# A change to a kernel

A Trainium2 kernel in raw Bass. Each change is traced through the code before it is run; then its result is given, and at the end why.

## The inputs

From the reference program:

~~~python
D_MODEL = 1024
BATCH = 1
SEQ = 256
DEPTH = 1
EPS = 1e-6
D_FF = 2816
MLA_HEADS = 8
MLA_Q_RANK = 384
MLA_KV_RANK = 256
MLA_NOPE = 64
MLA_ROPE = 32
MLA_V = 64
MLA_THETA = 10000.0
MLA_WIDTH = MLA_HEADS * MLA_V
DIL_HEADS = 8
DIL_HEAD_DIM = 64
DIL_PATTERNS = ((128, 1), (512, 4), (2048, 16))
DIL_WIDTH = DIL_HEADS * DIL_HEAD_DIM
ROPE_THETA = 500000.0
ROPE_DIM = DIL_HEAD_DIM // 4
N_BRANCH = 2
Q_BLOCK = 128
NEG = -1e30
IN_SPLITS = (MLA_Q_RANK, MLA_KV_RANK, MLA_ROPE, DIL_WIDTH, DIL_WIDTH, DIL_WIDTH, N_BRANCH * D_MODEL)
IN_DIM = int(sum(IN_SPLITS))
GRID_W = 64
CTX_LEN = 256
CONV_W = 3
M_HEADS = 4
M_HEAD_DIM = 128
M_WIDTH = M_HEADS * M_HEAD_DIM
M_CHUNK = 64
A_HEADS = 4
A_SUB_DIM = 64
A_V_DIM = 2 * A_SUB_DIM
A_WIDTH = A_HEADS * A_V_DIM
ROPE_BASE = 10000.0
ROPE_FREQS = A_SUB_DIM // 4
S_HEADS = 8
S_HEAD_DIM = 64
S_WIDTH = S_HEADS * S_HEAD_DIM
S_GROUPS = 2
S_STATE = 128
S_CHUNK = 64
S_CONV_DIM = S_WIDTH + 2 * S_GROUPS * S_STATE
N_BRANCH_2 = 3
def setup_inputs(seed=0):
    out = dict(first_inputs(seed))
    for name, value in second_inputs(seed + 1).items():
        if name != "x":
            out[name + "_2"] = value
    return out
def setup_inputs(seed=0):
    import zlib
    import numpy as np
    out = dict(_drawn_inputs(seed))
    spreads = {}
    factors = {'ffn2_post_g': 3.69,
     'b_mod_2': 3.35,
     'norm1_g_2': 6.407,
     'norm2_g_2': 5.452,
     'm_conv_w_2': 3.408,
     'm_conv_b_2': 200.0,
     'm_igate_b_2': 200.0,
     'm_fgate_b_2': 2.906,
     'm_norm_g_2': 21.651,
     'a_qnorm_g_2': 8.0,
     'a_knorm_g_2': 8.0,
     'a_lambda_2': 8.0,
     'a_subln_g_2': 22.159,
     's_conv_b_2': 25.104,
     's_d_2': 200.0,
     's_norm_g_2': 8.0}
    for name, (base, spread) in spreads.items():
        noise = np.random.default_rng([zlib.crc32(name.encode()), seed]).standard_normal(out[name].shape)
        drawn = base * np.exp(spread * noise) if base else spread * noise
        out[name] = __import__('jax').numpy.asarray(drawn.astype(out[name].dtype))
    for name, factor in factors.items():
        out[name] = (out[name] * factor).astype(out[name].dtype)
    return out
~~~

## The kernel

This version passes the check below. Parts that the changes do not touch are left out, as marked.

~~~python
from contextlib import ExitStack
import numpy as np
import concourse.bass as bass
from concourse import mybir
F32 = mybir.dt.float32
F32R = mybir.dt.float32r
I32 = mybir.dt.int32
ALU = mybir.AluOpType
ACT = mybir.ActivationFunctionType
AX_X = mybir.AxisListType.X
P = 128
T = 256
TT = 2 * T
# ... lines 14 to 16 left out
FC = FF // P
TILE = 1024
RING = 6
EPS = 1e-6
NEG = -1e30
HEADS = 8
Q_RANK, KV_RANK, NOPE, ROPE_D = 384, 256, 64, 32
SCALE_MLA = float(NOPE + ROPE_D) ** -0.5
# ... lines 25 to 72 left out
AT = {(m, n): t for t, (m, _, n) in enumerate(ORDER)}
# ... lines 74 to 78 left out
    return at, n
VEC, NVEC = columns([
    ("ffn1_pre", 8), ("ffn1_post", 8), ("mix_pre", 8), ("mix_post", 8), ("ffn2_pre", 8), ("ffn2_post", 8),
    ("bgate", 16), ("q_norm", 3), ("kv_norm", 2), ("norm1", 8), ("norm2", 8), ("bmod", 48),
    ("mconv", 24), ("mconv_b", 8), ("mnorm", 4), ("aqn", 1), ("akn", 1), ("subln", 1),
    ("sconv", 24), ("sconv_b", 8), ("sskip", 4), ("snorm", 4), ("fconv", 3 * 2 * FC),
# ... lines 85 to 91 stand in the diff
def table_constants():
    c = np.zeros((P, NCST), np.float32)
    put = lambda name, a: c.__setitem__((slice(0, a.shape[0]), slice(CST[name], CST[name] + a.shape[1])), a)
    put("ident", np.eye(P, dtype=np.float32))
    r = np.zeros((P, ROPE_D), np.float32)
    half = ROPE_D // 2
    for m in range(half):
        r[64 + m + half, m] = -1.0
        r[64 + m, m + half] = 1.0
    put("rot_mla", r)
    r = np.zeros((P, P), np.float32)
# ... lines 103 to 106 left out
    put("rot_dil", r)
    r = np.zeros((P, P), np.float32)
# ... lines 109 to 116 left out
    place = np.stack([t // grid_w, t % grid_w]).astype(np.float32)
    p = np.arange(P)
    ang = place[(p % 64) // 32][:, :] * inv[p % 16][:, None]
    put("cos_att", np.cos(ang).astype(np.float32))
    put("sin_att", np.sin(ang).astype(np.float32))
    f = np.zeros((P, 2), np.float32)
# ... lines 123 to 127 left out
    put("freq", f)
# ... lines 129 to 131 left out
    bias = np.where(count > 0, np.log(np.maximum(count, 1.0)), NEG).astype(np.float32)
    put("dil_bias", bias.reshape(2, P, T).transpose(1, 0, 2).reshape(P, 2 * T))
    s = np.ones((P, 1), np.float32)
    s[0:64] = -1.0
    put("sign", s)
    m = np.ones((P, T), np.float32)
# ... lines 138 to 149 stand in the diff
    return c
def regions(names, start=0):
    at, n = {}, start
    for name, width in names:
        at[name] = (n, width)
        n += width
    return at, n
MEM, END_COMMON = regions([
    ("ring", RING * TILE), ("h", DC * T), ("u", DC * TT), ("vec", NVEC), ("cst", NCST),
    ("hidden", 2 * T), ("silu", 2 * T), ("root", T), ("inv", T), ("ones", P), ("small", 448), ("modc", 96),
    ("scratch", 4096), ("gates", 24 * T)])
SPLIT_AT = MEM["gates"][0]
# ... lines 162 to 165 left out
ARENA_2, END_2 = regions([
# ... lines 167 to 169 left out
ATT, _ = regions([("aq", 1024), ("ak", 2048), ("av", 2048), ("after_av", 16), ("mo", 1024), ("ya", 1024)],
# ... lines 171 to 207 left out
NORM_AT = {name: i for i, name in enumerate(NORMS)}
# ... lines 209 to 211 left out
SQ_BASE = {name: sum(SQUARES.get(m, 4) for m in NORMS[:i]) for i, name in enumerate(NORMS)}
SCALED = ["ffn1_pre", "mix_pre", "ffn2_pre", "norm2"]
POSTS = ["ffn1_post", "mix_post", "ffn2_post"]
FFNS = ["1", "2", "3"]
BANKED = ([f"cq{n}" for n in range(3)] + [f"ckv{n}" for n in range(2)]
          + [f"dq{n}" for n in range(4)] + ["kr"] + [f"dk{n}" for n in range(4)]
          + ["rdq0", "rdq1", "rdk0", "rdk1"] + [f"uk{n}" for n in range(4)] + [f"uq{n}" for n in range(4)]
          + [f"ruq{n}" for n in range(4)] + ["rkr"] + [f"g1_{n}" for n in range(16)]
          + [f"m1_{n}" for n in range(8)]
# ... lines 221 to 229 stand in the diff
    "ish", "krow", "rq", "kb0", "kb1", "kb2", "kb3", "raq0", "raq1", "rak0", "rak1"]
SMALL.sort(key=lambda n: BANK_AT[n])
SMALL_AT = {name: i for i, name in enumerate(SMALL)}
CONV = ([("mk", n, 4 + n) for n in range(4)] + [("mq", n, n) for n in range(4)]
        + [("sx", n, n) for n in range(4)] + [("sb", n, 4 + n) for n in range(2)]
        + [("sc", n, 6 + n) for n in range(2)])
def tile_of(name):
    for m in ("g1_", "g2_"):
# ... lines 238 to 246 left out
def two_blocks(nc, dram):
    with ExitStack() as ctx:
        start = -(-nc.sbuf_base // 32) * 32
        low = ctx.enter_context(nc.sbuf_tensor("low", [P, SPLIT_AT], F32))
        high = ctx.enter_context(nc.sbuf_tensor("high", [P, END_ALL - SPLIT_AT], F32))
        parts = nc.alloc_sbuf_tensor_at("parts", [P, END_PARTS], F32R, offset=start + 4 * SPLIT_AT)
        psum = ctx.enter_context(nc.psum_tensor("psum", [P, 8, 512], F32))
        sems = {}
        def S(name):
            if name not in sems:
                sems[name] = ctx.enter_context(nc.semaphore(name))
            return sems[name]
        def place(at, width):
            if at < SPLIT_AT:
                return low[:, at:at + width]
            return high[:, at - SPLIT_AT:at - SPLIT_AT + width]
# ... lines 263 to 274 left out
        u2 = view(MEM, "u", DC)
        vec = view(MEM, "vec")
        cst = view(MEM, "cst")
# ... lines 278 to 280 left out
        silu = view(MEM, "silu", 2)
# ... lines 282 to 287 left out
        branch_uppers = nc.alloc_sbuf_tensor_at("branch_uppers", [P, 6 * TILE], F32R, offset=start + 4 * (ARENA_2["xdt"][0] - 6 * TILE))
        branch_parts = nc.alloc_sbuf_tensor_at("branch_parts", [P, 6 * 4 * T], F32R,
                                               offset=start + 4 * ARENA_2["xdt"][0])
        bp = branch_parts[:, :].rearrange("p (b x c t) -> p b x c t", b=3, x=2, c=4)
# ... lines 292 to 322 left out
        rq = small[:, 120:136]
# ... lines 324 to 327 left out
        eps = small[:, 440:441]
        row_exp = small[:, 441:442]
        ident = cst[:, CST["ident"]:CST["ident"] + P]
        def c(name, width, a=0, b=P):
            return cst[a:b, CST[name]:CST[name] + width]
        def v(name, i=0, a=0, b=P):
            return vec[a:b, VEC[name] + i:VEC[name] + i + 1]
# ... lines 335 to 354 left out
        mst, ym = A2("mst", 6), A2("ym", 4)
        sx, sB, sC, sz, ys = A2("sx", 4), A2("sB", 2), A2("sC", 2), A2("sz", 4), A2("ys", 4)
        x_tokens = place(ARENA_2["xdt"][0], 2048).rearrange("p (s f) -> p s f", s=4)
        both_ways = [place(at, 1024).rearrange("p (s t) -> p s t", s=4)
                     for at in (ARENA_2["xdt"][0] + 2048, ARENA_2["xdt"][0] + 3072,
                                ARENA_2["mk"][0], ARENA_2["mk"][0] + 1024)]
        sg = place(ARENA_2["sg"][0], 2048).rearrange("p (g s t) -> p g s t", g=2, s=4)
# ... lines 362 to 364 left out
        aq, ak, av, ya = (view(ATT, n, 4) for n in ("aq", "ak", "av", "ya"))
        raw, z, sp, da, bsum, mrow, r0 = (view(ROWS, n) for n in ("raw", "z", "sp", "da", "b", "m", "r0"))
        colr = view(ROWS, "colr", 4)
        sc0 = MEM["scratch"][0]
        arg = low[:, sc0:sc0 + 2048].rearrange("p (x s t) -> p x s t", x=2, s=4)
        wgt = low[:, sc0 + 2048:sc0 + 4096].rearrange("p (x s t) -> p x s t", x=2, s=4)
        prob2 = low[:, sc0:sc0 + 2048].rearrange("p (x b k) -> p x b k", x=2, b=2)
# ... lines 372 to 380 stand in the diff
        cg, ca = (place(ARENA_2["sz"][0] + n * TT, TT).rearrange("p (a b) -> p a b", a=2)
                  for n in range(2))
        def bank_free(eng, name):
            i = BANK_AT[name]
            if i >= 2:
                eng.wait_ge(S(f"bank{i % 2}_read"), i // 2)
        def product_ready(eng, name):
            if name in SMALL_AT:
                eng.wait_ge(S("small_products"), SMALL_AT[name] + 1)
            else:
                eng.wait_ge(S("tiles_used"), tile_of(name) + 1)
        def evacuated(eng, *names):
            for name in names:
                i = BANK_AT[name]
                eng.wait_ge(S(f"bank{i % 2}_read"), i // 2 + 1)
        def bank(name):
            return psum[:, PJ[BANK_AT[name] % 2], :]
        def read_done(name):
            return S(f"bank{BANK_AT[name] % 2}_read")
# ... lines 400 to 413 left out
        def _(sp_):
# ... lines 415 to 420 left out
            with sp_.Fori(1, NT // RING) as i:
                for s in range(RING):
                    sp_.wait_ge(S("tiles_used"), (i - 1) * RING + s + 1)
                    sp_.dma_start(ring[:, s, :], dram["stream"][bass.ds(i * RING + s, 1)].rearrange("a p n -> (a p) n"))\
                       .then_inc(S(f"slot{s}_loaded"), 16)
            for t in range(NT // RING * RING, NT):
                sp_.wait_ge(S("tiles_used"), t - RING + 1)
# ... lines 428 to 433 left out
        def _(pe):
            def tile_wait(t, more=0):
                pe.wait_ge(S(f"slot{t % RING}_loaded"), more * 16 + 16 * (t // RING + 1))
                return ring[:, t % RING, :]
            def cols(t, out, rhs, more=0, chunk_ready=lambda k: None):
                w = tile_wait(t, more)
# ... lines 440 to 442 left out
                mm.then_inc(S("tiles_used"), 1)
# ... lines 444 to 446 left out
            def split_cols(t, out, hi, lo, chunk_ready=lambda k: None):
# ... lines 448 to 451 left out
                mm.then_inc(S("tiles_used"), 1)
# ... lines 453 to 465 left out
            def split_wide(name, toks, hi, lo, banks):
                for kk in range(4):
# ... lines 468 to 475 left out
                    mm.then_inc(S("tiles_used"), 1)
# ... lines 477 to 505 left out
            def ffn(k):
                base = FC * k
                def gate_up(par, t, more=0, hid=None):
                    if hid is not None:
                        pe.wait_ge(S("hidden_ready"), hid)
                    for a in range(2):
# ... lines 512 to 523 left out
                        mm.then_inc(S("tiles_used"), 1)
# ... lines 525 to 532 left out
                                mm.then_inc(S("tiles_used"), 1)
# ... lines 534 to 542 left out
                    mm.then_inc(S("tiles_used"), 1)
# ... lines 544 to 577 left out
            def wide(name, toks, lhs, banks):
                for kk in range(4):
                    w = tile_wait(AT[(name, kk)])
                    for n in range(toks):
                        for j in range(2):
                            mm = pe.matmul(psum[:, banks[n], :], lhs(2 * kk + j, n), w[:, j * 512:(j + 1) * 512],
                                           start=kk + j == 0, stop=kk + j == 4)
                    mm.then_inc(S("tiles_used"), 1)
# ... lines 586 to 596 left out
            def project(name, out=None, rhs=u1k, **kw):
                bank_free(pe, name)
                cols(tile_of(name), bank(name)[:, 0:T] if out is None else out, rhs, **kw)
# ... lines 600 to 643 left out
                mm.then_inc(S("tiles_used" if n == 3 else "small_products"), 1)
# ... lines 645 to 649 left out
            mm.then_inc(S("tiles_used"), 1)
# ... lines 651 to 732 left out
                        mm.then_inc(S("tiles_used"), 1)
# ... lines 734 to 759 left out
                    mm.then_inc(S("tiles_used"), 1)
# ... lines 761 to 775 left out
            both = lambda k: u2[:, k, :]
            lat = lambda k: u2[:, k, T:TT]
# ... lines 778 to 786 left out
            pe.matmul(bank("ish")[0:64, :], ident[:, 16:80], raw[:, :], start=True, stop=True)\
              .then_inc(S("small_products"), 1)
# ... lines 789 to 836 left out
            def m_rows(hd):
                if hd:
                    pe.wait_ge(S("m_args"), 2 * hd)
                for d in range(2):
                    own = slice(32 * d, 32 * d + 32)
# ... lines 842 to 866 left out
            def s_rows(hd):
# ... lines 868 to 871 left out
                else:
                    pe.wait_ge(S("s_args"), 2 * (hd - 1))
                for d in range(2):
                    own = slice(64 + 32 * d, 96 + 32 * d)
# ... lines 876 to 879 left out
            def s_sum_pair(n):
                if n:
                    pe.wait_ge(S("s_out"), 2 * n)
# ... lines 883 to 905 left out
            for n in range(4):
                project(f"g2_{8 + 2 * n}", None, lat)
                s_rows(2 * n + 1)
                project(f"g2_{9 + 2 * n}", None, lat)
# ... lines 910 to 912 left out
            def memory_turn():
                pe.wait_ge(S("s_args"), 16)
# ... lines 915 to 918 left out
                                          m_heads[:, k, hd, :], ident)
                mm.then_inc(S("m_turned"), 1)
            def space_sums():
                pe.wait_ge(S("branch_squares"), 1)
                for f in range(4):
# ... lines 924 to 975 stand in the diff
                    mm = pe.matmul(psum[:, (0 if i % 2 == 0 else 6) + b, :], aq[64 * b:64 * b + 64, hd, j * P:(j + 1) * P],
                                   ak[64 * b:64 * b + 64, hd, :], start=True, stop=True)
                mm.then_inc(S("a_scores"), 1)
            def a_turn(i):
                pe.wait_ge(S("a_probs"), i + 1)
# ... lines 981 to 985 left out
            def a_values(i):
# ... lines 987 to 989 left out
                for s in range(4):
                    mm = pe.matmul(psum[:, 3, 0:P], av[:, s, i // 2 * P:(i // 2 + 1) * P], probt2[:, i % 2, s, :],
# ... lines 992 to 999 left out
            def spread_head(hd):
                pe.wait_ge(S("head_inverses"), 2 if hd == 3 else 1)
                out = head_spread(hd)
                for j in range(2):
                    mm = pe.matmul(out[:, j * P:(j + 1) * P],
                                   head_inverses[:, 2 * hd + j:2 * hd + j + 1].broadcast_to([P, P]), ident,
# ... lines 1006 to 1011 stand in the diff
                if i < 7:
                    project(f"g2_{17 + i}", None, lat)
                a_turn(i)
                if i:
                    a_values(i - 1)
# ... lines 1017 to 1020 left out
            def branch(m, pair, a):
# ... lines 1022 to 1026 left out
                for k in range(4):
                    pe.wait_ge(S("branch_parts"), (1, 3 + k, 2)[s])
                    mm = split_product(branch_bank(pair, m, a), w, slice((4 * a + k) * P, (4 * a + k + 1) * P),
                                       (bp[:, s, 0, k], bp[:, s, 1, k]), k == 0, k == 3)
                if a:
                    mm.then_inc(S("tiles_used"), 1)
# ... lines 1033 to 1046 left out
            pe.wait_ge(S("branches"), 9)
# ... lines 1048 to 1053 left out
            def out_chunks(n, first, last, start):
# ... lines 1055 to 1059 left out
                if last == DC:
                    mm.then_inc(S("tiles_used"), 1)
# ... lines 1062 to 1076 left out
        def _(act):
# ... lines 1078 to 1082 left out
            def square_pair(k, src, scale=1.0, to=sq):
                act.activation(to[:, 2 * k:2 * k + 2, :], src, ACT.Square, scale=scale).then_inc(S("squares"), 1)
            def square_chunk(n, src, scale=1.0, to=sq):
                act.activation(to[:, n, :], src, ACT.Square, scale=scale).then_inc(S("squares"), 1)
            def take_root(name, features):
                i = NORM_AT[name]
                act.wait_ge(S("sums"), i + 1)
                act.activation(roots[:, 2 * i:2 * i + 2], psum[:, SUMS, 2 * i:2 * i + 2], ACT.Sqrt,
                               scale=1.0 / features, bias=eps).then_inc(S("roots"), 2)
            def take_root_deferred(name):
# ... lines 1093 to 1095 left out
                if pre != "mix_pre":
                    act.wait_ge(S("sums"), i + 1)
                    act.activation(roots[:, 2 * i:2 * i + 2], psum[:, SUMS, 2 * i:2 * i + 2], ACT.Sqrt,
                                   scale=1.0 / features).then_inc(S("roots"), 2)
# ... lines 1100 to 1102 left out
                for j in range(2):
                    act.activation(roots[:, 2 * i + j:2 * i + j + 1], psum[:, SUMS, 2 * i + j:2 * i + j + 1], ACT.Sqrt,
                                   scale=1.0 / features, bias=eps_rows[:, e + j:e + j + 1]).then_inc(S("roots"), 1)
            def copy_inverse(name, dst):
                act.wait_ge(S("spread"), NORM_AT[name] + 1)
                act.activation(dst, half_bank(SUMS, 1), ACT.Copy).then_inc(S("inv_copied"), 1)
            def input_upper(k, n, g):
                act.activation(u_hi[:, n, :], h[:, n, :], ACT.Identity, scale=v(g, n)).then_inc(S("input_upper"), 1)
# ... lines 1111 to 1113 left out
            def upper(k, j, more=0):
                t = AT[(f"gate{FFNS[k]}", 0)] + j
                act.wait_ge(S(f"slot{t % RING}_loaded"), more * 16 + 16 * (t // RING + 1))
                if k or j >= RING or not isinstance(more, int):
                    act.wait_ge(S("tiles_used"), more * RING + (t - RING + 1))
# ... lines 1119 to 1147 left out
            def ffn(k, beside=lambda i: None, tail=lambda par: None):
                base = FC * k
                def gate(par, f, reuse, more=None):
                    act.wait_ge(S("gates_scaled"), f + (base + 1))
                    act.activation(silu[:, par, :], silu[:, par, :], ACT.Silu).then_inc(S("silus"), 1)
                feed_forward(k, gate, beside, tail)
            def ffn_conv():
                base = 2 * FC
                def gate(par, f, reuse, more):
                    used = AT[("up3", f)] + 1 if isinstance(f, int) else more * RING + (AT[("up3", 2 + par)] + 1)
                    act.wait_ge(S("tiles_used"), used)
                    act.wait_ge(S("hidden_ready"), f + (base - 1))
                    for s, dst in enumerate((cg, ca)):
                        act.activation(dst[:, par, :], half_bank(PJ[par], s), ACT.Identity,
                                       scale=vec[:, bass.ds(f + (VEC["fconv"] + FC * (2 + s)), 1)])\
# ... lines 1163 to 1170 left out
                act.wait_ge(S("tiles_used"), max([t - RING] + last[-1:]) + 1)
# ... lines 1172 to 1179 left out
            def copy_bank(name, dst, src=None, func=ACT.Copy, **kw):
                product_ready(act, name)
                act.activation(dst, bank(name)[:, 0:T] if src is None else src, func, **kw).then_inc(read_done(name), 1)
# ... lines 1183 to 1221 left out
                        act.wait_ge(S("tiles_used"), AT[(f"down{FFNS[k]}", FC - 1)] + 1)
# ... lines 1223 to 1273 left out
            act.wait_ge(S("tiles_used"), AT[("dv", 3)] + 1)
            for n in range(2):
                act.activation(vd[:, n, :], psum[:, n, :], ACT.Identity,
                               scale=inverses[:, 2 * NORM_AT["mix_pre"] + n:2 * NORM_AT["mix_pre"] + n + 1])\
# ... lines 1278 to 1283 left out
            act.wait_ge(S("tiles_used"), AT[("uv", 0)] + 1)
# ... lines 1285 to 1291 left out
            def exps(k):
# ... lines 1293 to 1296 left out
                for j in range(2):
                    src = sbias[:, k % 2, j, :] if k < 8 else psum[:, k % 2, j * T:(j + 1) * T]
                    act.activation(prob[:, k % 2, j, :], src, ACT.Exp, bias=negmax[:, x + j:x + j + 1],
                                   scale=1.0 if k < 8 else SCALE_MLA, accum_out=den[:, x + j:x + j + 1])\
# ... lines 1301 to 1310 left out
            for k in range(16):
                evacuated(act, f"g1_{k}")
                act.activation(gates[:, k, :], rt[:, k % 2 * T:(k % 2 + 1) * T], ACT.Tanh, scale=0.5,
                               bias=bhalf[:, k:k + 1]).then_inc(S("g1_done"), 1)
# ... lines 1315 to 1328 left out
                    act.wait_ge(S("tiles_used"), AT[("out1", n - 2)] + 1)
# ... lines 1330 to 1335 left out
            act.wait_ge(S("tiles_used"), AT[("out1", 6)] + 1)
            square_chunk(6, out_acc[6], 0.5)
            uppers(1, 3, 4)
            act.wait_ge(S("tiles_used"), AT[("out1", 7)] + 1)
# ... lines 1340 to 1351 left out
            def shift_ctx(i):
                act.wait_ge(S("prescaled"), i + 1)
                act.activation(p2_hi_ctx[:, bass.ds(i, 1), :], u2[:, bass.ds(i, 1), 0:T], ACT.Identity,
                               bias=modc[:, bass.ds(i, 1), 1:2]).then_inc(S("input_uppers"), 1)
# ... lines 1356 to 1380 left out
            def conv(i, between=None):
# ... lines 1382 to 1388 left out
                act.activation(dst, src, ACT.Identity, scale=v(table, 8 + wt)).then_inc(S("conv_center2"), 1)
                evacuated(act, name)
                act.activation(dst, dst, ACT.Silu, bias=v(table + "_b", wt)).then_inc(S("conv_done"), 1)
# ... lines 1392 to 1397 left out
            act.activation(sp, sp, ACT.Ln, bias=1.0).then_inc(S("rows_log"), 1)
# ... lines 1399 to 1402 left out
            act.wait_ge(S("tiles_used"), AT[("mv", 3)] + 1)
# ... lines 1404 to 1413 left out
            act.activation(t0, psum[:, 0, :], ACT.Copy).then_inc(S("cols_copied"), 1)
            act.wait_ge(S("cols_turned"), 3)
            act.activation(m_floor, psum[:, 3, 0:P], ACT.Copy).then_inc(S("cols_copied"), 1)
            for n in range(4):
                copy_bank(f"sz{n}", sz[:, n, :], None, ACT.Silu)
                act.wait_ge(S("x_turned"), n + 1)
                act.activation(x_tokens[:, n, :], psum[:, 3 if n % 2 else 0, :], ACT.Copy).then_inc(S("x_copied"), 1)
            def m_scores(hd):
# ... lines 1422 to 1424 left out
                act.activation(mst[:, 0:4, :], psum[:, 2:4, :], ACT.Copy, scale=SCALE_M).then_inc(S("m_scores_part"), 1)
                act.activation(mst[:, 4:6, :], psum[:, 2, :], ACT.Copy, scale=SCALE_M).then_inc(S("m_scores_copied"), 1)
# ... lines 1427 to 1440 left out
            for i in range(8):
# ... lines 1442 to 1446 left out
                if i >= 6:
                    act.wait_ge(S("sg_ready"), i - 5)
                    act.activation(sg[:, i - 6], psum[:, 2:4, :], ACT.Copy).then_inc(S("sg_copied"), 1)
# ... lines 1450 to 1459 left out
            def s_out(hd):
                r = slice(64 * (hd % 2), 64 * (hd % 2) + 64)
                act.wait_ge(S("s_sums"), hd // 2 * 2 + 2)
                act.activation(ys[r, hd // 2, :], psum[r, 6 + hd % 2, 0:T], ACT.Copy).then_inc(S("s_out"), 1)
            s_exps(0)
            for hd in range(8):
                copy_bank(f"g2_{8 + hd}", gates[:, 8 + hd, :], None, ACT.Tanh, scale=0.5)
# ... lines 1467 to 1469 left out
                    m_squares(3)
                elif hd % 2 == 0:
                    s_out(hd - 2)
                    s_out(hd - 1)
            s_out(6)
# ... lines 1475 to 1506 stand in the diff
                if i >= 2:
                    act.wait_ge(S("a_turned"), i - 1)
                x = 2 * (i % 2)
                for b in range(2):
                    act.activation(prob2[:, i % 2, b, :], psum[:, (0 if i % 2 == 0 else 6) + b, :], ACT.Exp,
                                   bias=negmax[:, x + b:x + b + 1], scale=rq[:, 2 * i + b:2 * i + b + 1],
                                   accum_out=den[:, x + b:x + b + 1]).then_inc(S("a_exps"), 1)
            def head_squares(hd):
                act.wait_ge(S("a_out"), 2 * hd + 2)
                act.activation(sq_heads[:, hd, :], ya[:, hd, :], ACT.Square).then_inc(S("branch_squares"), 1)
            a_exps(0)
            for i in range(8):
                if i < 7:
                    copy_bank(f"g2_{17 + i}", gates[:, 17 + i, :], None, ACT.Tanh, scale=0.5)
# ... lines 1521 to 1527 left out
                act.activation(probt2[:, i % 2], psum[:, 2, :], ACT.Copy).then_inc(S("a_turned_copied"), 1)
# ... lines 1529 to 1533 left out
            def head_root(first, last, count):
                act.wait_ge(S("head_sums"), count)
                act.activation(head_roots[:, 2 * first:2 * last], psum[:, 1 if first == 3 else 0, 2 * first:2 * last],
                               ACT.Sqrt, scale=1.0 / 128, bias=eps).then_inc(S("head_roots"), 1)
            def head_upper(hd):
                act.wait_ge(S("branches"), 6 + hd)
                act.activation(bp[:, 1, 0, hd], ya[:, hd, :], ACT.Copy).then_inc(S("branch_uppers"), 1)
# ... lines 1541 to 1579 left out
        def _(dve):
# ... lines 1581 to 1623 left out
            def lower(k, j, more=0):
                t = AT[(f"gate{FFNS[k]}", 0)] + j
                dve.wait_ge(S("upper_ready"), more * RING + (3 * FC * k + j + 1))
                dve.tensor_tensor(ring_lo[:, j % RING, :], ring[:, t % RING, :], ring_hi[:, j % RING, :],
                                  ALU.subtract).then_inc(S("lower_ready"), 1)
            def lower_hidden(par, count):
                dve.wait_ge(S("hidden_upper"), count + 1)
                dve.tensor_tensor(hidden_lo[:, par, :], hidden[:, par, :], hidden_hi[:, par, :],
                                  ALU.subtract).then_inc(S("hidden_split"), 1)
            def lower_input(k, n, g):
                dve.wait_ge(S("input_upper"), DC * k + n + 1)
                dve.scalar_tensor_tensor(out=u_lo[:, n, :], in0=h[:, n, :], scalar=v(g, n), in1=u_hi[:, n, :],
                                         op0=ALU.mult, op1=ALU.subtract).then_inc(S("input_split"), 1)
# ... lines 1637 to 1677 left out
                    dve.wait_ge(S("tiles_used"), gate_done + 1)
# ... lines 1679 to 1758 left out
                    link(dve.tensor_scalar(ang[:, n, s, :], posf, c("freq", 2)[:, n:n + 1], None, ALU.mult))
# ... lines 1760 to 1773 left out
            def rotate(x, rows, name, sin, cos, t, heads, done):
                product_ready(dve, name)
                width = heads * T
                rot = bank(name)[rows, 0:width].rearrange("p (a b) -> p a b", a=heads)
                wide_ = lambda a: a.unsqueeze(1).broadcast_to([rows.stop - rows.start, heads, T])
                tt = t[rows, 0:width].rearrange("p (a b) -> p a b", a=heads)
                dve.tensor_tensor(tt, rot, wide_(sin), ALU.mult).then_inc(read_done(name), 1)
                link(dve.tensor_tensor(x, x, wide_(cos), ALU.mult))
                evacuated(dve, name)
                dve.tensor_tensor(x, x, tt, ALU.add).then_inc(S(done), 1)
            product_ready(dve, "kr")
            dve.tensor_tensor(kr[64:96, :], bank("kr")[64:96, 0:T], inv_mix[64:96, :], ALU.mult).then_inc(read_done("kr"), 1)
            all_rows, mla_rows = slice(0, P), slice(64, 96)
# ... lines 1787 to 1926 left out
            dve.tensor_scalar(z, raw, c("sign", 1), row_bias, ALU.mult, ALU.add).then_inc(S("rows_z"), 1)
# ... lines 1928 to 1954 left out
            dve.scalar_tensor_tensor(out=r0[0:64, :], in0=bank("ish")[0:64, :], scalar=v("row_ibias", 0, 0, 64),
                                     in1=bsum[0:64, :], op0=ALU.add, op1=ALU.subtract).then_inc(read_done("ish"), 1)
# ... lines 1957 to 1963 left out
            link(dve.tensor_tensor_scan(rowl[64:96, :], c("reset", T, 64, 96), da[64:96, T:TT], 0.0, ALU.mult, ALU.add))
            link(dve.tensor_tensor_scan(rowl[96:P, ::-1], c("reset", T, 96, P)[:, ::-1], da[96:P, 0:T][:, ::-1], 0.0,
                                        ALU.mult, ALU.add))
# ... lines 1967 to 1988 left out
            dve.wait_ge(S("tiles_used"), AT[("sz", 3)] + 1)
# ... lines 1990 to 2035 left out
            def s_args(hd):
                dve.wait_ge(S("s_rows"), hd + 1)
                dve.wait_ge(S("cols_shifted"), 2)
                for d in range(2):
# ... lines 2040 to 2045 left out
                    dve.tensor_tensor(arg[:, d].rearrange("p s (j t) -> p s j t", j=4),
                                      row.unsqueeze(1).broadcast_to([P, 4, 4, CHUNK]),
                                      col.broadcast_to([P, 4, 4, CHUNK]), ALU.add).then_inc(S("s_args"), 1)
# ... lines 2049 to 2070 left out
            for hd in range(8):
                if hd < 7:
                    s_args(hd + 1)
                s_weights(hd)
            dve.wait_ge(S("s_out"), 8)
            for f in range(4):
                link(dve.scalar_tensor_tensor(out=ys[:, f, :], in0=sx[:, f, T:TT], scalar=v("sskip", f), in1=ys[:, f, :],
                                              op0=ALU.mult, op1=ALU.add))
            dve.tensor_tensor(ys, ys, sz, ALU.mult).then_inc(S("ys_done"), 1)
# ... lines 2080 to 2083 left out
               .then_inc(S("m_scaled"), 1)
            dve.wait_ge(S("m_turned"), 1)
            dve.tensor_tensor(ym.rearrange("p (b h) t -> p b (h t)", b=2), psum[:, 2:4, :],
                              mo.rearrange("p (b h) t -> p b (h t)", b=2), ALU.mult).then_inc(S("branches"), 1)
            dve.wait_ge(S("branch_roots"), 1)
            link(dve.reciprocal(hidden, hidden))
            for f in range(4):
                dve.scalar_tensor_tensor(out=ys[:, f, :], in0=ys[:, f, :], scalar=v("snorm", f), in1=hidden[:, f // 2, :],
                                         op0=ALU.mult, op1=ALU.mult).then_inc(S("branches"), 1)
# ... lines 2093 to 2118 stand in the diff
                dve.wait_ge(S("a_scores"), i + 1)
                if i >= 2:
                    dve.wait_ge(S("a_exps"), 2 * (i - 1))
                link(dve.tensor_reduce(dmax[:, x:x + 2], psum[:, b:b + 2, :], AX_X, ALU.max))
                dve.scalar_tensor_tensor(out=negmax[:, x:x + 2], in0=dmax[:, x:x + 2], scalar=-1.0,
                                         in1=rq[:, 2 * i:2 * i + 2], op0=ALU.mult, op1=ALU.mult).then_inc(S("a_negmax"), 1)
# ... lines 2125 to 2146 left out
            def head_norm(hd):
                dve.wait_ge(S("head_spread"), max(hd + 1, 2))
                dve.scalar_tensor_tensor(out=ya[:, hd, :], in0=ya[:, hd, :], scalar=g_sub, in1=head_spread(hd),
                                         op0=ALU.mult, op1=ALU.mult).then_inc(S("branches"), 1)
            def head_lower(hd):
                dve.wait_ge(S("branch_uppers"), 3 + hd)
                dve.tensor_tensor(bp[:, 1, 1, hd], ya[:, hd, :], bp[:, 1, 0, hd], ALU.subtract)\
                   .then_inc(S("branch_parts"), 1)
# ... lines 2155 to 2166 left out
            def gated(dst, m, pair):
                s = ["wm", "wat", "ws"].index(m)
                bank_ = psum[:, {"wm": (4, 0), "ws": (5, 1), "wat": (2, 3)}[m][pair % 2], :]
                dve.wait_ge(S("tiles_used"), AT[(m, pair)] + 1)
# ... lines 2171 to 2176 left out
            for pair in range(4):
# ... lines 2178 to 2180 left out
                gated(silu, "ws", pair).then_inc(S("branch_wm_ws"), 1)
# ... lines 2182 to 2189 left out
                else:
                    dve.wait_ge(S("tiles_used"), AT[("wat", 3)] + 1)
# ... lines 2192 to 2203 left out
            for n in range(DC):
                dve.wait_ge(S("tiles_used"), AT[("out2", n if n > 5 else n | 1)] + 1)
# ... lines 2206 to 2218 left out
            for n in range(DC):
                if n < 6:
                    dve.wait_ge(S("down_pairs"), 6 + n // 2 + 1)
                else:
                    dve.wait_ge(S("tiles_used"), AT[("down3", FC - 1)] + 1)
# ... lines 2224 to 2226 left out
        def _(pool):
            def weights_lower(first, last):
                at = lambda t: SPLIT_INDEX[t if isinstance(t, int) else AT[t]]
                for i in range(at(first), at(last) + 1):
                    t = SPLIT_TILES[i]
                    pool.wait_ge(S("weight_uppers"), i + 1)
                    pool.tensor_tensor(tile_lo[:, t % RING, :], ring[:, t % RING, :], weight_place(t),
                                       ALU.subtract).then_inc(S("weights_split"), 1)
                pool.wait_ge(S("weights_split"), at(last) + 1)
            def lower(k, j, more=0):
                t = AT[(f"gate{FFNS[k]}", 0)] + j
                pool.wait_ge(S("upper_ready"), more * RING + (3 * FC * k + j + 1))
                pool.tensor_tensor(ring_lo[:, j % RING, :], ring[:, t % RING, :], ring_hi[:, j % RING, :],
                                   ALU.subtract).then_inc(S("lower_ready_2"), 1)
# ... lines 2241 to 2290 left out
            pool.wait_ge(S("tiles_used"), AT[("down2", FC - 1)] + 1)
# ... lines 2292 to 2358 left out
def _vectors(x):
    vec = np.zeros((P, NVEC), np.float32)
    def put(name, a):
        vec[:a.shape[0], VEC[name]:VEC[name] + a.shape[1]] = a
# ... lines 2363 to 2369 left out
    put("aqn", np.tile(x["a_qnorm_g_2"].reshape(64, 1), (2, 1)))
    put("akn", np.tile(x["a_knorm_g_2"].reshape(64, 1), (2, 1)))
# ... lines 2372 to 2407 left out
~~~

## The check

Each version is built for the chip and then run in the instruction-level simulator with its race detector on. The run must end, and the outputs must be finite and agree with the reference within bounds. A version can fail by a data race, a semaphore race, a deadlock, NaN or inf, wrong values, a read of memory that it has not written, or a refusal by the build. The simulator fills memory that was never written with NaN and refuses most reads of bytes that still belong to an earlier tile.

## Change 1, to the kernel above

~~~diff
--- before.py
+++ after.py
@@ -85,7 +85,7 @@
     ("row_bias", 1), ("row_ibias", 1), ("row_alog", 1), ("cond", 16)])
 CST, NCST = columns([
     ("ident", P), ("rot_mla", ROPE_D), ("rot_dil", P), ("rot_att", P), ("cos_att", T), ("sin_att", T),
-    ("freq", 2), ("dil_bias", 2 * T), ("sign", 1), ("reset", T), ("sel_k", 32), ("sel_kt", 4 * P), ("half", 2)])
+    ("freq", 2), ("dil_bias", 2 * T), ("sign", 1), ("reset", T), ("sel_k", 32), ("sel_kt", P), ("half", 2)])
 ROW_F = (0, 32)
 ROW_I = (16, 48)
 ROW_DT = (64, 96)
@@ -138,12 +138,13 @@
     m[:96, 0::CHUNK] = 0.0
     m[96:, CHUNK - 1::CHUNK] = 0.0
     put("reset", m)
-    k = np.zeros((P, 4, 8), np.float32)
+    k = np.zeros((P, 32), np.float32)
+    k[0:64, 0] = k[64:, 1] = 1.0
+    put("sel_k", k)
+    k = np.zeros((P, P), np.float32)
     for n in range(4):
-        for b in range(2):
-            k[64 * b:64 * b + 64, n, 2 * n + b] = 1.0
-    put("sel_k", k.reshape(P, 32))
-    put("sel_kt", k.transpose(2, 1, 0).reshape(8, 4 * P))
+        k[32 * n, 0:64] = k[32 * n + 1, 64:] = 1.0
+    put("sel_kt", k)
     h = np.zeros((P, 2), np.float32)
     h[0:64, 0] = h[64:, 1] = 1.0
     put("half", h)
@@ -221,9 +222,9 @@
           + ["rows"] + [f"mk{n}" for n in range(4)] + [f"mq{n}" for n in range(4)] + ["ish"]
           + [f"mo{n}" for n in range(4)] + [f"sx{n}" for n in range(4)] + [f"sb{n}" for n in range(2)]
           + [f"sc{n}" for n in range(2)] + [f"sz{n}" for n in range(4)] + [f"g2_{n}" for n in range(16)]
-          + [f"aq{n}" for n in range(4)] + [f"ak{n}" for n in range(4)]
-          + ["krow", "rq", "g2_16", "kb0", "kb1", "kb2", "kb3", "raq0", "raq1", "rak0", "rak1"]
-          + [f"g2_{n}" for n in range(17, 24)])
+          + [f"aq{n}" for n in range(4)] + ["ak0", "raq0", "ak1", "raq1", "ak2", "rak0", "ak3", "rak1",
+                                            "krow", "rq", "kb0", "kb1", "kb2", "kb3"]
+          + [f"g2_{n}" for n in range(16, 24)])
 BANK_AT = {name: i for i, name in enumerate(BANKED)}
 SMALL = ["kr", "rdq0", "rdq1", "rdk0", "rdk1", "uk0", "uk1", "uk2"] + [f"uq{n}" for n in range(4)] + [
     f"ruq{n}" for n in range(4)] + ["rkr"] + [f"m1_{n}" for n in (0, 2, 4, 6)] + [
@@ -372,9 +373,9 @@
         probt2 = low[:, sc0 + 2048:sc0 + 3072].rearrange("p (x s t) -> p x s t", x=2, s=4)
         sqa = low[:, sc0:sc0 + 2048].rearrange("p (a b) -> p a b", a=4)
         sq_heads = place(ARENA_2["xdt"][0] + 6 * TILE, 1024).rearrange("p (a b) -> p a b", a=4)
-        sqq = low[:, sc0 + 2048:sc0 + 3072].rearrange("p (a b) -> p a b", a=4)
-        krow_r = low[0:8, sc0 + 3072:sc0 + 3584]
-        krow_i = low[0:8, sc0 + 3584:sc0 + 4096]
+        sqq = low[:, sc0 + 3072:sc0 + 4096].rearrange("p (a b) -> p a b", a=4)
+        krow_r = place(ARENA_2["xdt"][0] + 2048, 512)
+        krow_i = place(ARENA_2["xdt"][0] + 2560, 512)
         pos_i = A1("kr").bitcast(I32)
         ang = A1("sb", 2, 2)
         posf = rt[:, 0:T]
@@ -924,52 +925,71 @@
                     mm = pe.matmul(psum[:, 6, f // 2 * T:(f // 2 + 1) * T], ones, tmp[:, f, :],
                                    start=f % 2 == 0, stop=f % 2 == 1)
                 mm.then_inc(S("branch_sums"), 1)
+            def turn_pair(name, x):
+                bank_free(pe, name)
+                pe.matmul(bank(name), c("rot_att", P), x, start=True, stop=True).then_inc(S("small_products"), 1)
+            def key_sums():
+                bank_free(pe, "krow")
+                pe.wait_ge(S("k_squares"), 4)
+                for n in range(4):
+                    mm = pe.matmul(bank("krow")[32 * n:32 * n + 32, :], c("sel_k", 32), sqa[:, n, :], start=True, stop=True)
+                mm.then_inc(S("small_products"), 1)
+            def query_sums():
+                bank_free(pe, "rq")
+                pe.wait_ge(S("q_squares"), 4)
+                for hd in range(4):
+                    for j in range(2):
+                        i = 2 * hd + j
+                        mm = pe.matmul(bank("rq")[:, 2 * i:2 * i + 2], sqq[:, hd, j * P:(j + 1) * P], c("half", 2),
+                                       start=True, stop=True)
+                mm.then_inc(S("small_products"), 1)
+            def spread_keys(n):
+                pe.wait_ge(S("k_inverse"), 1)
+                bank_free(pe, f"kb{n}")
+                own = slice(32 * n, 32 * n + 32)
+                pe.matmul(bank(f"kb{n}"), cst[own, CST["sel_kt"]:CST["sel_kt"] + P], krow_i[own, :],
+                          start=True, stop=True).then_inc(S("small_products"), 1)
             for n in range(4):
                 project(f"aq{n}", None, lat)
                 if n == 1:
                     memory_turn()
                 elif n == 2:
                     space_sums()
-            for n in range(4):
-                project(f"ak{n}", bank(f"ak{n}"), both)
-            pe.wait_ge(S("s_args"), 16)
+            project("ak0", bank("ak0"), both)
+            evacuated(pe, "aq0", "aq1")
+            turn_pair("raq0", aq[:, 0:2, :])
+            project("ak1", bank("ak1"), both)
+            evacuated(pe, "aq2", "aq3")
+            turn_pair("raq1", aq[:, 2:4, :])
+            project("ak2", bank("ak2"), both)
+            evacuated(pe, "ak0", "ak1")
+            turn_pair("rak0", ak[:, 0:2, T:TT])
+            project("ak3", bank("ak3"), both)
             pe.wait_ge(S("branches"), 1)
-            wide("av", 4, lambda k, n: u2[:, k, n * P:(n + 1) * P], (0, 1, 2, 3))
-            bank_free(pe, "krow")
-            pe.wait_ge(S("a_squares"), 2)
-            for n in range(4):
-                mm = pe.matmul(bank("krow")[0:8, :], c("sel_k", 32)[:, 8 * n:8 * n + 8], sqa[:, n, :],
-                               start=n == 0, stop=n == 3)
-            mm.then_inc(S("small_products"), 1)
-            bank_free(pe, "rq")
-            for hd in range(4):
-                for j in range(2):
-                    i = 2 * hd + j
-                    mm = pe.matmul(bank("rq")[:, 2 * i:2 * i + 2], sqq[:, hd, j * P:(j + 1) * P], c("half", 2),
-                                   start=True, stop=True)
-            mm.then_inc(S("small_products"), 1)
-            project("g2_16", None, lat)
-            pe.wait_ge(S("k_inverse"), 1)
-            for n in range(4):
-                bank_free(pe, f"kb{n}")
-                pe.matmul(bank(f"kb{n}"), cst[0:8, CST["sel_kt"] + n * P:CST["sel_kt"] + (n + 1) * P], krow_i,
-                          start=True, stop=True).then_inc(S("small_products"), 1)
-            for n in range(2):
-                bank_free(pe, f"raq{n}")
-                pe.wait_ge(S("aq_scaled"), 1)
-                pe.matmul(bank(f"raq{n}"), c("rot_att", P), aq[:, 2 * n:2 * n + 2, :], start=True, stop=True)\
-                  .then_inc(S("small_products"), 1)
-            for n in range(2):
-                bank_free(pe, f"rak{n}")
-                evacuated(pe, "kb2", "kb3")
-                pe.matmul(bank(f"rak{n}"), c("rot_att", P), ak[:, 2 * n:2 * n + 2, T:TT], start=True, stop=True)\
-                  .then_inc(S("small_products"), 1)
+            pe.wait_ge(S("branch_roots"), 1)
+            pe.wait_ge(S("s_out"), 8)
+            for kk in range(4):
+                w = tile_wait(AT[("av", kk)])
+                for n, b in enumerate((6, 7, 2, 3)):
+                    for j in range(2):
+                        mm = pe.matmul(psum[:, b, :], u2[:, 2 * kk + j, n * P:(n + 1) * P], w[:, j * 512:(j + 1) * 512],
+                                       start=kk + j == 0, stop=kk + j == 4)
+                mm.then_inc(S("tiles_used"), 1)
+                if kk == 0:
+                    evacuated(pe, "ak2", "ak3")
+                    turn_pair("rak1", ak[:, 2:4, T:TT])
+                    key_sums()
+                    query_sums()
+                elif kk < 3:
+                    spread_keys(2 * kk - 2)
+                    spread_keys(2 * kk - 1)
             def a_scores(i):
                 hd, j = i // 2, i % 2
-                if i < 2:
+                if i == 0:
                     pe.wait_ge(S("att_roped"), 4)
+                    evacuated(pe, "kb0", "kb1", "kb2", "kb3")
+                elif i == 1:
                     pe.wait_ge(S("av_copied"), 4)
-                    pe.wait_ge(S("s_out"), 8)
                 else:
                     pe.wait_ge(S("a_exps"), 2 * (i - 1))
                 for b in range(2):
@@ -1006,6 +1026,7 @@
                                    start=True, stop=True, skip_group_check=True)
                 mm.then_inc(S("head_spread"), 1)
             a_scores(0)
+            project("g2_16", None, lat)
             for i in range(8):
                 if i < 7:
                     a_scores(i + 1)
@@ -1475,32 +1496,33 @@
             s_out(7)
             act.wait_ge(S("m_squares"), 8)
             act.activation(m_roots, m_square_sums, ACT.Sqrt, scale=1.0 / 128, bias=eps).then_inc(S("m_roots"), 1)
-            copy_bank("aq0", aq[:, 0, :])
+            def queries(n):
+                product_ready(act, f"aq{n}")
+                act.activation(sqq[:, n, :], bank(f"aq{n}")[:, 0:T], ACT.Square).then_inc(S("q_squares"), 1)
+                copy_bank(f"aq{n}", aq[:, n, :], None, ACT.Identity, scale=v("aqn"))
+            queries(0)
             act.wait_ge(S("ys_done"), 1)
             act.activation(tmp[:, 0:4, :], ys, ACT.Square).then_inc(S("branch_squares"), 1)
-            copy_bank("aq1", aq[:, 1, :])
-            copy_bank("aq2", aq[:, 2, :])
+            queries(1)
+            queries(2)
             act.wait_ge(S("branch_sums"), 1)
             act.activation(hidden, psum[:, 6, :], ACT.Sqrt, scale=1.0 / 256, bias=eps).then_inc(S("branch_roots"), 1)
-            copy_bank("aq3", aq[:, 3, :])
+            queries(3)
             for n in range(4):
-                copy_bank(f"ak{n}", ak[:, n, :], bank(f"ak{n}"))
+                product_ready(act, f"ak{n}")
+                act.activation(sqa[:, n, :], bank(f"ak{n}"), ACT.Square).then_inc(S("k_squares"), 1)
+                copy_bank(f"ak{n}", ak[:, n, :], bank(f"ak{n}"), ACT.Identity, scale=v("akn"))
                 if n == 1:
                     act.wait_ge(S("branches"), 1)
                     act.activation(bp[:, 0, 0], ym, ACT.Copy).then_inc(S("branch_uppers"), 1)
                 if n == 2:
                     act.wait_ge(S("branches"), 5)
                     act.activation(bp[:, 2, 0], ys, ACT.Copy).then_inc(S("branch_uppers"), 1)
-            for n in (2, 3):
-                evacuated(act, f"aq{n}", f"ak{n}")
-            act.activation(sqa, ak, ACT.Square).then_inc(S("a_squares"), 1)
-            act.activation(sqq, aq, ACT.Square).then_inc(S("a_squares"), 1)
+            copy_bank("krow", krow_r, bank("krow"), ACT.Sqrt, scale=1.0 / 64, bias=eps)
+            copy_bank("rq", rq, bank("rq")[:, 0:16], ACT.Sqrt, scale=1.0 / 64, bias=eps)
             act.wait_ge(S("tiles_used"), AT[("av", 3)] + 1)
-            for n in range(4):
-                act.activation(av[:, n, :], psum[:, n, :], ACT.Copy).then_inc(S("av_copied"), 1)
-            act.wait_ge(S("branches"), 5)
-            copy_bank("krow", krow_r, bank("krow")[0:8, :], ACT.Sqrt, scale=1.0 / 64, bias=eps[0:8, :])
-            copy_bank("rq", rq, bank("rq")[:, 0:16], ACT.Sqrt, scale=1.0 / 64, bias=eps)
+            for n, b in enumerate((6, 7, 2, 3)):
+                act.activation(av[:, n, :], psum[:, b, :], ACT.Copy).then_inc(S("av_copied"), 1)
             copy_bank("g2_16", gates[:, 16, :], None, ACT.Tanh, scale=0.5)
             def a_exps(i):
                 act.wait_ge(S("a_negmax"), i + 1)
@@ -2093,26 +2115,21 @@
             for n, b, whole in ((1, 0, ym), (2, 2, ys)):
                 dve.wait_ge(S("branch_uppers"), n)
                 dve.tensor_tensor(bp[:, b, 1], whole, bp[:, b, 0], ALU.subtract).then_inc(S("branch_parts"), 1)
-            dve.wait_ge(S("a_squares"), 2)
-            dve.tensor_scalar(aq, aq, v("aqn"), None, ALU.mult).then_inc(S("aq_scaled"), 1)
+            rt2 = place(MEM["silu"][0], 2 * T)
+            for n, (x, name) in enumerate([(aq[:, 0:2, :], "raq0"), (aq[:, 2:4, :], "raq1"),
+                                           (ak[:, 0:2, T:TT], "rak0"), (ak[:, 2:4, T:TT], "rak1")]):
+                if n:
+                    dve.wait_ge(S("att_roped"), n)
+                rotate(x, all_rows, name, c("sin_att", T), c("cos_att", T), rt2, 2, "att_roped")
             evacuated(dve, "krow")
             dve.reciprocal(krow_i, krow_r).then_inc(S("k_inverse"), 1)
             evacuated(dve, "rq")
             link(dve.reciprocal(rq, rq))
             link(dve.tensor_scalar(rq, rq, SCALE_64, None, ALU.mult))
+            dve.wait_ge(S("att_roped"), 4)
             for n in range(4):
                 product_ready(dve, f"kb{n}")
-                dve.scalar_tensor_tensor(out=ak[:, n, :], in0=ak[:, n, :], scalar=v("akn"), in1=bank(f"kb{n}"),
-                                         op0=ALU.mult, op1=ALU.mult).then_inc(read_done(f"kb{n}"), 1)
-            rt2 = place(MEM["silu"][0], 2 * T)
-            for n in range(2):
-                if n:
-                    dve.wait_ge(S("att_roped"), 1)
-                rotate(aq[:, 2 * n:2 * n + 2, :], all_rows, f"raq{n}", c("sin_att", T), c("cos_att", T), rt2, 2, "att_roped")
-            for n in range(2):
-                dve.wait_ge(S("att_roped"), 2 + n)
-                rotate(ak[:, 2 * n:2 * n + 2, T:TT], all_rows, f"rak{n}", c("sin_att", T), c("cos_att", T), rt2, 2,
-                       "att_roped")
+                dve.tensor_tensor(ak[:, n, :], ak[:, n, :], bank(f"kb{n}"), ALU.mult).then_inc(read_done(f"kb{n}"), 1)
             def a_maxima(i):
                 x = 2 * (i % 2)
                 b = 0 if i % 2 == 0 else 6
~~~

### Trace

1. The diff, hunk by hunk.
 - Constants: `sel_kt` shrinks from 4*P to P columns. `sel_k` becomes a [128,32] selector and `sel_kt` a [128,128] one, with ones in rows 32n and 32n+1.
 - `BANKED`: the order becomes aq0-3, ak0, raq0, ak1, raq1, ak2, rak0, ak3, rak1, krow, rq, kb0-3, g2_16 onward.
 - Buffers: `sqq` moves to sc0+3072..4096. `krow_r` and `krow_i` become 128-row places at xdt+2048 and xdt+2560.
 - PE: new helpers. Rotations are interleaved with the ak projections, av goes to banks 6,7,2,3, and the waits of `a_scores` change.
 - PE: `project("g2_16")` moves after `a_scores(0)`.
 - ACT: `queries` and the ak loop square from PSUM and scale by the gain while copying. The `a_squares` waits go.
 - DVE: the rotations come first, then the key and query inverses, then the multiply by kb.

2. Constants. `key_sums` writes `bank("krow")[32 * n:32 * n + 32, :]` with a 32-column stationary operand. All 128 rows are therefore written: rows 32n and 32n+1 with the head sums, the other 30 with zero. The root of 0 + eps is about 1e-3 and its reciprocal about 1000, which is finite, and `sel_kt` gives those rows weight 0. For n=0 and n=3 the spread uses 32 rows from partition 0 and 96, both legal row tile positions. Four `start=True` matmuls share one bank, but in four quadrants; the Trainium skill's PSUM page states that a first matmul clears bits only over the bank and the quadrants it writes. This hunk is sound.

3. Does moving the rotation ahead of the inverse norm change the values? The key factor is one number per token and 64-row half, and the query factor is applied as the `scale=rq` of the exponential. Provided that `rot_att` stays inside each half (its lines are left out, and 64 is the sub-head width), the factor commutes with the rotation. The gain is applied before the rotation in both versions. The squares come from `bank(...)` before the gain, as they did from the unscaled copies. The values agree.

4. Order of `small_products`. Sorted by `BANK_AT`, the tail of `SMALL` is raq0, raq1, rak0, rak1, krow, rq, kb0..kb3. PE issues raq0, raq1, rak0, then after av's kk=0 rak1, krow and rq, then kb0 and kb1 at kk=1, kb2 and kb3 at kk=2. The two orders match, and each adds one increment.

5. Banks of av. Bank 6 was read by the `branch_roots` Sqrt, banks 6 and 7 by `s_out`, and banks 2:4 by the `ym` multiply, which increments `branches`. PE waits `branches` 1, `branch_roots` 1 and `s_out` 8 before the first av matmul. The removed `s_args` 16 wait still stands in `memory_turn`, earlier on PE, so `a_scores(0)` into banks 0 and 1 follows those reads. `a_scores(1)` into 6 and 7 waits `av_copied` 4. These accesses are ordered.

6. The new bank chain, with b the index of aq0: aq0..aq3 are b..b+3, ak0 b+4, raq0 b+5, ak1 b+6, raq1 b+7, ak2 b+8, rak0 b+9, ak3 b+10, rak1 b+11. The ak products share one parity and the rotations the other. `bank_free` waits for `bank{i % 2}_read` to reach `i // 2`, which is the read of index i-2.
 - ak0 needs aq2 read, by ACT.
 - raq0 needs aq3 read, by ACT, plus aq0 and aq1 evacuated.
 - ak1 needs ak0 read, by ACT.
 - raq1 needs raq0 read, which only DVE's `rotate` does: `dve.tensor_tensor(tt, rot, wide_(sin), ALU.mult).then_inc(read_done(name), 1)`.
 - ak2 needs ak1 read, by ACT.

7. Can DVE reach that first `rotate` while PE stands at raq1? In front of it DVE still has the context lines `for n, b, whole in ((1, 0, ym), (2, 2, ys)):` and `dve.wait_ge(S("branch_uppers"), n)`. Its second trip requires `branch_uppers` >= 2. In the older code this came before DVE's work on aq and no ak projection stood on PE behind a rotation's bank wait that needs a DVE read; now ak2 and ak3 do.

8. Who brings `branch_uppers` to 2? On ACT, the ak loop runs `product_ready`, Square, `copy_bank`, then the branches.
 - n=0: ak0 is squared and copied.
 - n=1: ak1 is squared and copied; after `branches` 1, `bp[:, 0, 0]` is written and the count becomes 1.
 - n=2: `product_ready(act, "ak2")` comes first, waiting `tiles_used` >= tile_of("ak2") + 1. Only after that copy does `bp[:, 2, 0]` bring the count to 2.
 
 The other printed source, `head_upper`, waits `branches` 6+hd and is defined later. `head_lower` waiting for 3+hd agrees with exactly two earlier increments.

9. Who makes ak2's product? On PE, `project("ak2", bank("ak2"), both)` comes after `turn_pair("raq1", aq[:, 2:4, :])`, and `turn_pair` begins with `bank_free(pe, name)`. By step 6 that wait needs raq0's read. The chain is PE at raq1 on DVE's read of raq0, DVE at `branch_uppers` 2 on ACT, ACT at ak2's product on PE. The engines run separate instruction streams synchronised through semaphores, per the Trainium skill's architecture page, and no one of the three can skip its own wait.

10. Could the read count already be high enough? raq1's wait is (b+7)//2 on its parity. The reads before it number one per index below b+5 of that parity, ending with aq3, so the count is one short until raq0 is read. ACT squares from PSUM increment `q_squares` and `k_squares`, not the bank semaphores, so they add nothing. `tiles_used` cannot cover ak2 either, since PE alone raises it and stands in front of that projection. The loop closes on every schedule.

11. Remaining places. The Squares of `queries(n)` sit in front of the copy on the same ACT queue, which the skill calls strict FIFO, and that copy frees the bank. `sqq` at sc0+3072 overlaps the upper part of `wgt`; the last `wgt` readers precede `s_out`, and aq squares come after `s_out(7)` on ACT. `krow_r` is at xdt+2048, in a `both_ways` place whose users are partly left out; the hang comes earlier than the first write there. `rt2` in `silu` is reused only after `att_roped` n.

12. Weighing. Values, banks and product order hold in the printed lines. The three-engine cycle of steps 6 to 10 depends on no timing and is met before av, krow or any attention score. The forecast is a hang with PE at raq1, DVE at the second `branch_uppers` wait and ACT at ak2.

Verdict before the run: it deadlocks (chance of passing: 3 in 100).

### Result

The version deadlocked.

~~~text
DeadlockException: Deadlock detected!
simulate(): machine quiescent with 36 timeline(s) still parked — deadlock:
  core 0 I-4167: parked on SemWait { wait: SyncWait { sync_type: semaphore, id: 133, ant_name: Some("bank0_read"), wait_mode: sem_ge_imm, wait_value: Some(52), wait_reg: None }, receive_overhead_ns: 29 }
  core 0 I-6911: parked on SemWait { wait: SyncWait { sync_type: semaphore, id: 110, ant_name: Some("tiles_used"), wait_mode: sem_ge_imm, wait_value: Some(235), wait_reg: None }, receive_overhead_ns: 8 }
[cut]
~~~

## Trying a fix

Steps 6 to 10 found this loop. Counting `BANKED` puts `aq0` at 97 and `raq1` at 104, so the `bank0_read` wait for 52 is `bank_free` for `raq1`. The `tiles_used` wait for 235 is likely ACT's for `ak2`. The second `branch_uppers` increment has to precede that wait.

~~~diff
--- before.py
+++ after.py
@@ -1516,5 +1516,5 @@
                     act.wait_ge(S("branches"), 1)
                     act.activation(bp[:, 0, 0], ym, ACT.Copy).then_inc(S("branch_uppers"), 1)
-                if n == 2:
+                if n == 1:
                     act.wait_ge(S("branches"), 5)
                     act.activation(bp[:, 2, 0], ys, ACT.Copy).then_inc(S("branch_uppers"), 1)
~~~

After `ak1`, ACT waits only for `branches` 5, which DVE reaches from `memory_turn` and `branch_roots`, both earlier. DVE can then read `raq0`, and PE passes `raq1`. The later chain through `rak1`, `krow`, `rq` and `kb3` closes in order on paper. The remaining risk is an overlap in left-out layouts: `silu`, `sqq` and the `krow` buffers are now written at new times or places. That leaves the patch likely to pass. Chance of passing: 82 in 100.

The patched version passed the check.

The run confirms that placing ACT's second `bp` copy before its `ak2` wait ends the hang; the patched version was not run on a chip. The patch cures the fault and keeps the change, but ACT now reaches `ak2` only after `branches` 5. "Has to precede that wait" is false: DVE's two waits could follow its rotations instead (not run). "Waits only for `branches` 5" omits `act.wait_ge(S("branches"), 1)`.

## Why change 1 failed

The rule comes from the code: `bank_free` waits for the read of index i-2, so no product that this read depends on may stand behind that wait on PE. Before the change, DVE's `branch_uppers` waits were harmless. All four ak projections preceded the rotations on PE, and ACT's copies freed their banks, so ACT could bring the count to 2 before DVE had read any rotation's bank.

A chip would hang too: the waits are in the program, and each of the three can be met only by an engine that is itself held.

The trace in hindsight. The forecast was right. Steps 6 to 10 decided it: the new read chain, the two-trip `branch_uppers` loop, and the position of `ak2` behind `raq1`. One read per even index from 0 to 100 gives 51, so "one short until `raq0` is read" in step 10 agrees with the run. Step 11 left the earlier users of the `krow_r` place open, since they are partly left out; the failing run likely stopped before that write and settles nothing there. The patched version leaves those places and the av banks untouched, so its pass supports the closures of steps 2 to 5 and 11 in the simulator.

To carry over. When products are reordered in a two-bank rotation so that another engine's read now frees a bank, list every earlier wait on that reading engine and check that none needs a product issued after the blocked one.
